# A change to a kernel

A Trainium2 kernel in Tile. Each change is traced through the code before it is run; then its result is given, and at the end why.

## The inputs

From the reference program:

~~~python
D_MODEL = 1024
BATCH = 1
SEQ = 256
DEPTH = 1
DEC_BATCH = 1
DEC_SEQ = 2048
PAST_LEN = 512
GRID_W = 64
N_HEADS = 4
HEAD_DIM = 64
V_DIM = 2 * HEAD_DIM
ATTN_WIDTH = N_HEADS * V_DIM
QK_WIDTH = N_HEADS * 2 * HEAD_DIM
N_FOUR_GROUPS = 4
FOUR_GROUP = 128
FOUR_WIDTH = N_FOUR_GROUPS * FOUR_GROUP
PROJ_WIDTH = 2 * QK_WIDTH + ATTN_WIDTH + FOUR_WIDTH
MIX_WIDTH = ATTN_WIDTH + FOUR_WIDTH
D_FF = 4 * D_MODEL
ROPE_BASE = 10000.0
ROPE_AXIS_DIM = HEAD_DIM // 2
Q_BLOCK = 128
EPS = 1e-6
kernel_name = "hybrid_diffattn_fnet_prefix_dit_step"
_drawn_inputs = setup_inputs
def setup_inputs(seed: int = 0) -> dict:
    key = jax.random.key(seed)
    ks = jax.random.split(key, 24)
    f32 = jnp.float32
    nrm = lambda k, shape, s: (jax.random.normal(k, shape, f32) * s)
    return {
        'x_prompt': nrm(ks[0], (BATCH, SEQ, D_MODEL), 1.0),
        'x_sample': nrm(ks[1], (DEC_BATCH, DEC_SEQ, D_MODEL), 1.0),
        'c': nrm(ks[2], (DEC_BATCH, D_MODEL), 1.0),
        'cache_k': nrm(ks[3], (DEC_BATCH, DEPTH, PAST_LEN, N_HEADS, 2, HEAD_DIM), 1.0),
        'cache_v': nrm(ks[4], (DEC_BATCH, DEPTH, PAST_LEN, N_HEADS, V_DIM), 1.0),
        'c_ctx': nrm(ks[5], (D_MODEL,), 1.0),
        'w_mod': nrm(ks[6], (DEPTH, D_MODEL, 6 * D_MODEL), 0.5 * D_MODEL ** -0.5),
        'b_mod': nrm(ks[7], (DEPTH, 6 * D_MODEL), 0.02),
        'norm1_g': 1.0 + nrm(ks[8], (DEPTH, D_MODEL), 0.02),
        'w_in': nrm(ks[9], (DEPTH, D_MODEL, PROJ_WIDTH), D_MODEL ** -0.5),
        'q_norm_g': 1.0 + nrm(ks[10], (DEPTH, HEAD_DIM), 0.02),
        'k_norm_g': 1.0 + nrm(ks[11], (DEPTH, HEAD_DIM), 0.02),
        'lambda_q1': nrm(ks[12], (DEPTH, HEAD_DIM), 0.1),
        'lambda_k1': nrm(ks[13], (DEPTH, HEAD_DIM), 0.1),
        'lambda_q2': nrm(ks[14], (DEPTH, HEAD_DIM), 0.1),
        'lambda_k2': nrm(ks[15], (DEPTH, HEAD_DIM), 0.1),
        'subln_g': 1.0 + nrm(ks[16], (DEPTH, V_DIM), 0.02),
        'w_four': nrm(ks[17], (DEPTH, N_FOUR_GROUPS, FOUR_GROUP, FOUR_GROUP), FOUR_GROUP ** -0.5),
        'w_out': nrm(ks[18], (DEPTH, MIX_WIDTH, D_MODEL), MIX_WIDTH ** -0.5),
        'norm2_g': 1.0 + nrm(ks[19], (DEPTH, D_MODEL), 0.02),
        'w1': nrm(ks[20], (DEPTH, D_MODEL, D_FF), D_MODEL ** -0.5),
        'w2': nrm(ks[21], (DEPTH, D_FF, D_MODEL), D_FF ** -0.5),
    }
def setup_inputs(seed=0):
    import zlib
    import numpy as np
    out = dict(_drawn_inputs(seed))
    spreads = {}
    factors = {'cache_k': 4.783,
     'cache_v': 4.024,
     'norm1_g': 3.117,
     'q_norm_g': 8.0,
     'k_norm_g': 2.759,
     'lambda_q1': 8.0,
     'lambda_k1': 3.667,
     'lambda_q2': 64.0,
     'lambda_k2': 8.0,
     'subln_g': 23.943,
     'norm2_g': 6.17}
    for name, (base, spread) in spreads.items():
        noise = np.random.default_rng([zlib.crc32(name.encode()), seed]).standard_normal(out[name].shape)
        drawn = base * np.exp(spread * noise) if base else spread * noise
        out[name] = __import__('jax').numpy.asarray(drawn.astype(out[name].dtype))
    for name, factor in factors.items():
        out[name] = (out[name] * factor).astype(out[name].dtype)
    return out
~~~

## The kernel

This version passes the check below. Parts that the changes do not touch are left out, as marked.

~~~python
import functools
import math
from contextlib import ExitStack
import numpy as np
import concourse.bass as bass
import concourse.tile as tile
from concourse import mybir
from concourse.masks import make_identity
F32 = mybir.dt.float32
F32R = mybir.dt.float32r
AF = mybir.ActivationFunctionType
ALU = mybir.AluOpType
# ... lines 13 to 15 left out
P = 128
# ... lines 17 to 20 left out
NT = NP + NS
PAST = 512
H = 4
# ... lines 24 to 27 left out
TSTEP, AVS = 5.2, 6
FULL = (4, 14)
PSCALE = 512 / math.sqrt(256 * 128)
def f32(ap):
    return ap.bitcast(F32)
def body(tc, a, out):
    nc = tc.nc
    ctx = ExitStack()
    with ctx:
# ... lines 37 to 46 left out
        kd = [scratch(f"kd{s}", [H, 2, P, NK[s]]) for s in range(2)]
        vd = [scratch(f"vd{s}", [H, P, NK[s] // P, 2, P]) for s in range(2)]
        qd = [scratch(f"qd{s}", [H, (NS, NP)[s] // 256, P, 2, 2, 256]) for s in range(2)]
        att = [scratch(f"att{i}", [512, 2 * P]) for i in range(NT // 256)]
        rsd = [scratch(f"rs{h}", [NT // 256, 256]) for h in range(H)]
# ... lines 52 to 55 left out
        hop = [[scratch(f"hd{p}_{b}", [P, 4, 384]) for b in range(3)] for p in range(8)]
# ... lines 57 to 110 left out
        def setup_gains(pool, lq):
# ... lines 112 to 119 left out
            nc.vector.tensor_reduce(ls, lq[:, 0:2, :], axis=AX.X, op=ALU.add)
# ... lines 121 to 142 left out
        def mod_group_v(t2, sums, gi, w):
            for s in range(2):
                acc = t2(f"macc{gi}_{s}")
                for k in range(KD):
# ... lines 147 to 149 left out
                    else:
                        nc.vector.scalar_tensor_tensor(acc, wk, sc, acc, op0=ALU.mult, op1=ALU.add)
                nc.vector.tensor_reduce(sums[:, gi % 4, s, :], acc.rearrange("p (c i) -> p c i", i=32), axis=AX.X, op=ALU.add,
                                        apply_transpose=True)
        FIN = {}
# ... lines 155 to 170 left out
        def gate_store(t2, pps, n):
            c0 = (16, 40)[n]
            pr = pps.tile([P, 512], F32, tag="pg", name=f"pgate{n}")
            gr = t2(f"gr{n}")
            nc.tensor.transpose(pr[0:16, 0:P], modc[:, c0:c0 + 8, :].rearrange("p k s -> p (k s)"), ident)
            nc.scalar.copy(gr[0:16, 0:P], pr[0:16, 0:P])
            for s in range(2):
                nc.scalar.dma_start(gates[n][s].rearrange("(k p) -> k p", p=P), gr[s:16:2, 0:P])
# ... lines 179 to 184 left out
        def norm_sq(pool, xt, nm):
# ... lines 186 to 188 left out
            nc.vector.tensor_scalar(ss, ss, 1.0 / D, EPS, op0=ALU.mult, op1=ALU.add)
# ... lines 190 to 194 left out
        def norm(pool, xt, nm, dst=None):
            norm_sq(pool, xt, nm)
            norm_scale(xt, dst)
        def mod_T(pool, pps, xn, scale, shift0, s, nm, bufs=1):
# ... lines 199 to 210 left out
        with ExitStack() as c1:
# ... lines 212 to 240 left out
            def squares(i, m):
# ... lines 242 to 246 left out
                nc.vector.tensor_reduce(ss[:, m * 8:m * 8 + 8], sq.rearrange("p (g d) -> p g d", d=64), axis=AX.X, op=ALU.add)
                c = slice(m * 8, m * 8 + 8)
                nc.vector.tensor_scalar(ss[:, c], ss[:, c], 1.0 / 64, EPS, op0=ALU.mult, op1=ALU.add)
# ... lines 250 to 294 left out
            def head_T(src, nm):
                pt = pp.tile([P, 4, P], F32, tag="pt", name=f"pt{nm}")
                for h in range(H):
# ... lines 298 to 302 left out
                return [f32(x).rearrange("p (h t) -> p h t", h=H) for x in (hi, lo)]
# ... lines 304 to 325 left out
            def v_split(s, kt, src, nm):
# ... lines 327 to 329 left out
                for x, t in enumerate((hi, lo)):
                    nc.sync.dma_start(vd[s][:, :, kt, x, :].rearrange("h p e -> p h e"), f32(t).rearrange("p (h e) -> p h e", h=H))
# ... lines 332 to 384 left out
            with tc.manual_schedule():
                with tc.tile_pool(name="p0r", bufs=3) as rows, tc.tile_pool(name="p0m", bufs=KD - 3, side="right") as more:
# ... lines 387 to 400 left out
                    for k in range(KD):
                        for gi, w in enumerate((512, 512, 256)):
                            nc.tensor.matmul(pr[gi][0:2, :w], cols[:, k:k + 9:8], wm[k][:, gi * 512:gi * 512 + w], start=(k == 0), stop=(k == KD - 1))
                        for s in range(2):
# ... lines 405 to 407 left out
                            else:
                                nc.vector.scalar_tensor_tensor(acc[s], wk, sc, acc[s], op0=ALU.mult, op1=ALU.add)
# ... lines 410 to 419 left out
                with tc.tile_pool(name="p0h", bufs=6, reuse_waits="tile") as halves:
# ... lines 421 to 440 left out
                    for s in range(2):
                        nc.vector.tensor_reduce(sums[:, s, :], acc[s].rearrange("p (c i) -> p c i", i=32), axis=AX.X, op=ALU.add,
# ... lines 443 to 459 left out
                    def h_first(b):
                        for k in range(4 * b, 4 * b + 4):
                            sc, sh, dst = scale1[:, k, 1:2], modc[:, k, 1:2], h0[b][:, k % 4, :]
                            if k in (2, 3):
                                nc.vector.tensor_scalar(dst, at0(k), sc, sh, op0=ALU.mult, op1=ALU.add)
# ... lines 465 to 634 left out
        with ExitStack() as c2:
# ... lines 636 to 724 left out
            REV = {}
            def reverse(n, t):
                d, T = DD[n], n // P // 2
                REV[n, t] = ps = pp.tile([P, 512], F32, tag="y", name=f"rev{n}_{t}", bufs=3)
                nc.tensor.matmul(ps, jm, d[2 * T - 1 - t], start=True, stop=t == 0)
                if t:
                    nc.tensor.matmul(ps, k0, d[2 * T - t], start=False, stop=True)
            def even_odd(n, t):
                if (n, t) not in REV:
                    reverse(n, t)
                d, T, ps = DD[n], n // P // 2, REV.pop((n, t))
# ... lines 736 to 738 left out
                if t == 0:
                    V.tensor_copy(o[0:1, :], d[T][0:1, :])
# ... lines 741 to 756 left out
            def after(*at_):
                for fn, *args in AFTER.get(at_, ()):
                    fn(*args)
            def head_T2(m, pt):
                for h in range(H):
                    nc.tensor.transpose(pt[:, h * P:h * P + P], qko[m][:, h * P:h * P + P], ident)
                return [f32(x).rearrange("p (h t) -> p h t", h=H) for x in split(pt, f"qkT{LAST}_{m}")]
# ... lines 764 to 838 left out
        with ExitStack() as c3_:
            aks = [kv_even.enter_context(tc.tile_pool(name="a_ke", bufs=1, side="right", reuse_waits="tile")),
                   c3_.enter_context(tc.tile_pool(name="a_ko", bufs=1, side="right", reuse_waits="tile"))]
            at = c3_.enter_context(tc.tile_pool(name="a_t", bufs=2, reuse_waits="tile"))
# ... lines 843 to 846 left out
            pS = c3_.enter_context(tc.tile_pool(name="a_ps", bufs=5, space=PSUM, reuse_waits="tile"))
# ... lines 848 to 879 left out
            class Group:
                def __init__(self, hd, g):
                    self.hd, self.g, self.nm = hd, g, f"{hd.nm}_{g}"
# ... lines 883 to 886 left out
                    self.edge = 20 * g - 1 if hd.h == hd.s == 0 and g < 2 else None
                    self.last = hd.h == H - 1 and g == NS // 256 - 1
                    self.drain = hd.h == H - 1 and g == NS // 256 - 2
                def qload(self):
                    self.Q = at.tile([P, 2, 2, 256], F32R, tag="Q", name=f"Q{self.nm}", bufs=3)
                    nc.sync.dma_start(f32(self.Q), qd[self.hd.s][self.hd.h, self.g])
                    if self.nm == "s0_0":
                        shift(at, 128, "a")
                    self.op = aks[0] if self.last else at
# ... lines 896 to 905 left out
                    return (pS if tag == "S" else pT).tile([P, 512], F32, tag=tag, name=nm)
                def fill(self, j, m, b):
                    if m == 0 and b == 0:
                        nm = f"{self.nm}_{j}"
                        self.mx[j] = at.tile([P, 2, 8], F32, tag="mx", name=f"mx{nm}", bufs=4)
                        self.sm[j] = at.tile([P, 2, 8], F32, tag="smx", name=f"sm{nm}", bufs=4)
                        self.tot[j] = at.tile([P, 4], F32, tag="tot", name=f"tot{nm}", bufs=4)
                    w = min(512, self.hd.nk - b * 512)
                    S = self.bank(f"S{self.nm}_{j}_{m}_{b}", "S")
                    for x in range(2):
                        nc.tensor.matmul(S[:, :w], self.Q[:, x, m, j * P:j * P + P], self.hd.KS[m][:, b * 512:b * 512 + w],
                                         start=(x == 0), stop=(x == 1))
                    self.S[j, m, b] = S[:, :w]
                def rowmax(self, j, m, b):
                    nc.vector.tensor_reduce(self.mx[j][:, m, b:b + 1], self.S[j, m, b], axis=AX.X, op=ALU.max)
                def comb(self, j, m):
                    nc.vector.tensor_reduce(self.mx[j][:, m, 6:7], self.mx[j][:, m, 0:self.hd.nbk], axis=AX.X, op=ALU.max, negate=True)
                def exp(self, j, m, b):
                    nk, nm = self.hd.nk, f"{self.nm}_{j}"
                    c0 = b * 512
                    S = self.S.pop((j, m, b))
                    w = S.shape[1]
                    if m == 0:
                        if b == 0:
                            self.p0[j] = ap.tile([P, nk], F32, tag="P0", name=f"P0{nm}")
                        dst = self.p0[j][:, c0:c0 + w]
                    else:
                        x = int(c0 >= PCUT)
                        if (j, x) not in self.p1:
                            self.p1[j, x] = at.tile([P, min(nk, (PCUT, 2560 - PCUT)[x])], F32, tag=f"P1{x}_{self.hd.s}", name=f"P1{nm}_{x}")
                        dst = self.p1[j, x][:, c0 - x * PCUT:c0 - x * PCUT + w]
                    nc.scalar.activation(dst, S, AF.Exp, bias=self.mx[j][:, m, 6:7], accum_out=self.sm[j][:, m, b:b + 1])
                def combine(self, j):
                    nk, tot = self.hd.nk, self.tot[j]
                    nc.vector.tensor_reduce(tot[:, 0:2], self.sm[j][:, :, 0:self.hd.nbk], axis=AX.X, op=ALU.add)
                    nc.vector.reciprocal(tot[:, 2:3], tot[:, 1:2])
                    nc.gpsimd.tensor_scalar(tot[:, 3:4], tot[:, 0:1], tot[:, 2:3], nlam, op0=ALU.mult, op1=ALU.mult)
                    nc.gpsimd.tensor_scalar(self.s0e[:, j:j + 1], tot[:, 0:1], tot[:, 0:1], EPS, op0=ALU.mult, op1=ALU.mult)
                    for x in range(2):
                        lo, hi = (512 if j and self.last else 0, PCUT)[x], min(nk, (PCUT, 2560)[x])
                        if hi <= lo:
                            continue
                        p = self.p1[j, x][:, lo - x * PCUT:hi - x * PCUT]
                        d = self.p0[j][:, lo:hi]
                        nc.gpsimd.tensor_scalar(p, p, tot[:, 3:4], 0.0, op0=ALU.mult, op1=ALU.add)
                        nc.gpsimd.tensor_add(d, d, p)
                def combine_v(self, j):
                    d = self.p0[j][:, 0:512]
                    nc.vector.scalar_tensor_tensor(d, self.p1[j, 0][:, 0:512], self.tot[j][:, 3:4], d, op0=ALU.mult, op1=ALU.add)
                def tr(self, kb):
                    if not kb:
                        self.edge = -1 if self.last else None
                    if self.drain and kb == 10:
                        self.edge = -1
                    pt = self.bank(f"pt{self.nm}_{kb}", "pt")
                    for t in range(2):
                        for j in range(2):
                            c = (t * 2 + j) * P
                            nc.tensor.transpose(pt[:, c:c + P], self.p0[j][:, (kb + t) * P:(kb + t + 1) * P], ident)
                    self.pt[kb] = pt
                def ah(self, kb):
                    full = kb in self.hd.vf
                    t = at.tile([P, 512], F32 if full else F32R, tag="af" if full else "ah", name=f"ah{self.nm}_{kb}", bufs=2 if full else 4)
                    (nc.vector.tensor_copy if self.drain and kb == FULL[0] else nc.scalar.copy)(t, self.pt[kb])
                    self.A[kb] = [t]
                def al(self, kb):
                    t = at.tile([P, 512], F32R, tag="al", name=f"al{self.nm}_{kb}", bufs=4)
                    nc.vector.tensor_sub(t, self.pt[kb], f32(self.A[kb][0]))
                    self.A[kb].append(t)
                def mul(self, kb):
                    if self.po is None:
                        self.po = PRO()
                    A = self.A.pop(kb)
                    for t in range(2):
                        c = slice(t * 256, t * 256 + 256)
                        first = self.nmul == 0
                        self.nmul += 1
                        last = self.nmul == self.hd.nkt
                        if len(A) == 1:
                            x = P if kb in self.half and not t else 0
                            nc.tensor.matmul(self.po[:, x:256], self.hd.vf[kb][:, t, :], A[0][:, t * 256 + x:t * 256 + 256], start=first, stop=last)
                        else:
                            mm3(self.po[:, 0:256], self.hd.V[:, kb + t, 0, :], self.hd.V[:, kb + t, 1, :], A[0][:, c], A[1][:, c], first, last)
                def mul_part(self, kb):
                    self.half.append(kb)
                    nc.tensor.matmul(self.po[:, 0:P], self.hd.vf[kb][:, 0, :], self.A[kb][0][:, 0:P], start=False, stop=False)
                def o1(self):
# ... lines 993 to 999 stand in the diff
                        nc.tensor.matmul(PRO()[:, 256 + 2 * self.hd.s + j:257 + 2 * self.hd.s + j], self.osq[:, j * P:j * P + P], ones, start=True, stop=True)
                def o5(self):
                    self.oss = self.op.tile([P, 4], F32, tag="oss", name=f"oss{self.nm}")
                    nc.vector.scalar_tensor_tensor(self.oss[:, 0:2], PRO()[:, 256 + 2 * self.hd.s:258 + 2 * self.hd.s], 1.0 / P, self.s0e, op0=ALU.mult, op1=ALU.add)
                def opow(self):
                    pow_mhalf(self.oss[:, 2:4], self.oss[:, 0:2], 2)
                def place(self):
# ... lines 1007 to 1020 stand in the diff
                    super().qload()
                    self.tl = [at.tile([P, 10], F32, tag="tlp", name=f"tl{self.nm}_{j}") for j in range(2)]
                def scores(self, j, m):
                    for x in range(2):
                        nc.tensor.matmul(PRO()[:, 256:512], self.Q[:, x, m, j * P:j * P + P], self.hd.KS[m],
                                         start=False, stop=(x == 1), skip_group_check=True)
                def rowmax(self, j, m):
                    nc.vector.tensor_reduce(self.tl[j][:, m:m + 1], PRO()[:, 256:512], axis=AX.X, op=ALU.max, negate=True)
                def exp(self, j, m):
                    d = at.tile([P, 256], F32, tag=f"P{m}_1", name=f"P{m}{self.nm}_{j}", bufs=2 - m)
                    (self.p1 if m else self.p0)[j] = d
                    nc.scalar.activation(d, PRO()[:, 256:512], AF.Exp, bias=self.tl[j][:, m:m + 1], accum_out=self.tl[j][:, 2 + m:3 + m])
                def combine(self, j):
                    t, p = self.tl[j], self.p1[j]
                    nc.vector.reciprocal(t[:, 4:5], t[:, 3:4])
                    nc.gpsimd.tensor_scalar(t[:, 5:6], t[:, 2:3], t[:, 4:5], nlam, op0=ALU.mult, op1=ALU.mult)
                    nc.gpsimd.tensor_scalar(self.s0e[:, j:j + 1], t[:, 2:3], t[:, 2:3], EPS, op0=ALU.mult, op1=ALU.mult)
                    nc.gpsimd.tensor_scalar(p, p, t[:, 5:6], 0.0, op0=ALU.mult, op1=ALU.add)
                    nc.gpsimd.tensor_add(self.p0[j], self.p0[j], p)
                def ah(self):
                    t = at.tile([P, 512], F32R, tag="ahp", name=f"ah{self.nm}", bufs=1)
                    nc.scalar.copy(t, self.pt[0])
                    self.A[0] = [t]
                def al(self):
                    t = at.tile([P, 512], F32R, tag="alp", name=f"al{self.nm}", bufs=1)
                    nc.vector.tensor_sub(t, self.pt[0], f32(self.A[0][0]))
                    self.A[0].append(t)
                def mul(self):
                    (ah, al), V = self.A[0], self.hd.V
                    for t in range(2):
                        c = slice(t * 256, t * 256 + 256)
                        for n, (l, r) in enumerate(((0, ah), (1, ah), (0, al))):
                            nc.tensor.matmul(PRO()[:, 256:512], V[:, t, l, :], r[:, c], start=False, stop=(t == 1 and n == 2), skip_group_check=True)
                def o1(self):
                    self.oT = self.op.tile([P, 256], F32, tag="oT", name=f"oT{self.nm}", bufs=2)
                    nc.scalar.copy(self.oT, PRO()[:, 256:512])
            ev = []
            def add(t, fn, *args):
                ev.append((t, len(ev), fn, args))
            T = TSTEP
            u = T / 5.0
            def load_wout():
                ak = aks[0]
                wv = a["w_out"][0].rearrange("(k p) n -> p k n", p=P)
                ts = [ak.tile([P, NK[0]], F32R, tag=f"KS{m}_0", name=f"wout{m}") for m in range(2)]
                ts.append(ak.tile([P, NK[0] // P, 2, P], F32R, tag="V_0", name="wout2").rearrange("p t x e -> p (t x e)"))
                for n, k in ((0, 0), (0, 1), (1, 2), (1, 3), (2, 4), (2, 5), (2, 6), (2, 7)):
                    w = f32(ts[n])[:, k % 2 * D:k % 2 * D + D] if n < 2 else f32(ts[n])[:, (k - 4) * D:(k - 3) * D]
                    nc.sync.dma_start(w, wv[:, k, :])
                    WOUT.append(w)
                MIX0.append(f32(ts[2])[:, 4 * D:5 * D].rearrange("p (k t) -> p k t", t=P))
                nc.sync.dma_start(MIX0[0][:, 4:8, :], four[:, 0:P].rearrange("(k p) t -> p k t", p=P))
            def mix0_load():
                nc.sync.dma_start(MIX0[0][:, 0:4, :], att[0][:, 0:P].rearrange("(k p) t -> p k t", p=P))
            for h in range(H):
                hd, hp = Head(0, h), Head(1, h)
                base = h * 32 * T
                add(base - 18 * T + 0.7 if h else -3.04 * T, hd.load_k)
                add(base - 14 * T + 0.7 if h else 0.9 * T, hd.load_v)
                add(base + 2 * T + 0.7, hp.load_k)
                add(base + 2 * T + 0.71, hp.load_v)
                gp = Prompt(hp, 0)
                G = [base + (AVS + 4 * g) * T for g in range(8)]
                add(G[1] - 3 * T, gp.qload)
                for j in range(2):
                    for m in range(2):
                        for t, fn in ((0.4, gp.scores), (0.85, gp.rowmax), (2.7, gp.exp)):
# ... lines 1088 to 1095 stand in the diff
                    add(base - (4 if h or g > 1 else 3) * T + 0.6 * u if base else -3.03 * T, gr.qload)
                    for st in range(4):
                        j, m = divmod(st, 2)
                        t0 = base + st * T
                        for b in range(hd.nbk):
                            add(t0 - T + (0.76 + 0.66 * b) * u, gr.fill, j, m, b)
                            add(t0 - T + (1.26 + 0.66 * b) * u, gr.rowmax, j, m, b)
                            add(t0 + 0.66 * b * u, gr.exp, j, m, b)
                        add(t0 - 0.45 * u, gr.comb, j, m)
                        if m:
                            add(t0 + (4.5 if gr.last and j else 5.9) * u, gr.combine, j)
                            if gr.last and j:
                                add(t0 + T + 5.3 * u, gr.combine_v, j)
                    kbs = list(range(0, hd.nkt, 2))
                    for q in range(4):
                        w = base + (AVS + q) * T
                        if q % 2 == 0:
                            order = [kbs.pop(0) for _ in range(2)]
                            tr_t, ah_t, al_t = [0.7, 2.2], [3.3, 3.8], [4.6, 5.2]
                        else:
                            order = [kbs.pop(0) for _ in range(3)]
                            tr_t, ah_t, al_t = [0.7, 2.2, 3.86], [3.3, 3.8, 4.4], [None, 4.6, 5.2]
                        for n, kb in enumerate(order):
                            add(w + tr_t[n] * u, gr.tr, kb)
                            add(w + (2.0 if gr.drain and kb == FULL[0] else ah_t[n]) * u, gr.ah, kb)
                            if al_t[n]:
                                add(w + al_t[n] * u, gr.al, kb)
                            add(w + T + (3.9 + 0.01 * n) * u, gr.mul, kb)
# ... lines 1124 to 1137 stand in the diff
        ORDER = (1, 6, 2, 7, 5, 4, 3)
        NF = DFF // P // 2
        w1s = a["w1"][0].rearrange("(k p) f -> p k f", p=P)
        RAW, HR = {}, {}
        def bf(q):
            b, f = divmod(q, NF)
            return b, (NF - 1 - f if b % 2 else f)
        def raw(nm, src):
            t = ms1.tile([P, 512], F32, tag="raw", name=nm, bufs=8)
            nc.sync.dma_start(t.rearrange("p (k f) -> p k f", f=src.shape[-1]) if len(src.shape) == 3 else t, src)
            return t
        def w_load(q):
            RAW[q] = {}
            for n in range(2):
                c0 = n * (DFF // 2) + bf(q)[1] * P
                for m in range(2):
                    nm = f"a{n + 1}{m + 1}"
                    RAW[q][nm] = raw(f"{nm}_{q}", w1s[:, 4 * m:4 * m + 4, c0:c0 + P])
        def hr_load(nm, src):
            t = ms1.tile([P, 4, 384], F32, tag="hr", name=nm, bufs=3)
            nc.sync.dma_start(t, src)
            return t
        def h_load(b, p):
            HR[b, p] = hr_load(f"hr{b}_{p}", hop[p][b])
        OPB, AHEAD = 9, 6
        PO = (1, 2, 6, 7, 5, 3, 4)
        w2s = a["w2"][0].rearrange("(n k p) o -> p n k o", p=P, k=16)
        TR, TO, SR, SO, own = {}, {}, {}, {}, {}
        def op(nm, shared=True):
            if shared:
                return [ms2.tile([P, 512], F32R, tag=f"op{x}", name=f"op{x}{nm}", bufs=OPB) for x in "hl"]
            return [own["wk"].tile([P, 512], F32R, tag=f"t{x}", name=f"t{x}{nm}", bufs=16 + AHEAD - OPB) for x in "hl"]
        def t_load(n):
            p, k = PO[n // 16], n % 16
            TR[n] = []
            for rc in {1: (11,), 2: (21,), 3: (22,), 5: (0,), 7: (1,), 6: (2,), 4: (2, 21)}[p]:
                r, c = divmod(rc, 10)
                src = w2s[:, r - 1, k, (c - 1) * 512:c * 512] if r else tsum[k][:, c]
                TR[n].append(raw(f"b{rc}_{n}", src))
        def t_prep(n):
            src, *more = TR.pop(n)
            for t in more:
                nc.vector.tensor_sub(src, src, t)
            hi, lo = op(f"T{n}", n % (16 + AHEAD) < OPB)
            nc.scalar.copy(hi, src)
            nc.vector.tensor_sub(lo, src, f32(hi))
            TO[n] = hi, lo
        def s_load(m):
            i, r = divmod(m, 12)
            b, c = divmod(r, 4)
            SR[m] = hr_load(f"sr{m}", sop[PO[i]][b][:, 4 * c:4 * c + 4, :])
        def s_prep(m):
            src = SR[m // 2][:, m % 2 * 2:m % 2 * 2 + 2, :]
            pool, bufs = (ms2s, 2) if m % 3 < 2 else (own["t6"], 1)
            hi, lo = (pool.tile([P, 2, 384], F32R, tag=f"s{x}", name=f"s{x}{m}", bufs=bufs) for x in "hl")
            nc.scalar.copy(hi, src)
            nc.vector.tensor_sub(lo, src, f32(hi))
            SO[m] = hi, lo
        LEAD = 4
        NQ = 3 * NF
        TSETS = [b * NF + q for b, q0, w in ((0, 4, 5), (1, 1, 6), (2, 1, 5)) for q in range(q0, q0 + 2 * w, 2)]
        ITEMS = []
        for q in range(NQ):
            ITEMS += [(q, 1), (q, 6)] + ([(q - 1, 3)] if q else []) + [(q, 2), (q, 7), (q, 5), (q, 4)]
        ITEMS.append((NQ - 1, 3))
        def wset(q):
            return q - 1 if q and q % NF == 0 else q
        WO5, HO, LO, hp = {}, {}, [], {}
        LEFT = {1: "a11", 2: "a12", 3: "s4", 4: "a22", 5: "s1", 6: "s2", 7: "s3"}
        def w_cast(n):
            if n < len(ITEMS):
                q, p = wset(ITEMS[n][0]), ITEMS[n][1]
                if (q, p) not in WO5:
                    WO5[q, p] = op(f"W{q}_{p}")
                    nc.scalar.copy(WO5[q, p][0], RAW[q][LEFT[p]])
                    LO.append((q, p))
        def w_low():
            for q, p in LO:
                hi, lo = WO5[q, p]
                nc.vector.tensor_sub(lo, RAW[q][LEFT[p]], f32(hi))
# ... lines 1218 to 1274 left out
        with c3o, ExitStack() as c4, ExitStack() as c4x, ExitStack() as c4w:
            tm = c4.enter_context(tc.tile_pool(name="o_m", bufs=2, reuse_waits="tile"))
            wl1 = c4.enter_context(tc.tile_pool(name="o_wl", bufs=1, reuse_waits="tile"))
            t4 = c4.enter_context(tc.tile_pool(name="o_t", bufs=2, reuse_waits="tile"))
# ... lines 1279 to 1288 left out
            def w_split(hf, k0=0, k1=KD):
                c = slice(hf * 512, hf * 512 + 512)
                wh, wl = WO[hf]
                for k in range(k0, k1):
                    if k < H:
# ... lines 1294 to 1344 left out
            def finish(i):
# ... lines 1346 to 1356 left out
                T = [t4.tile([P, 4, P], F32, tag="ht", name=f"ht{n}_{t}", bufs=6) for n in range(4)]
                nc.gpsimd.tensor_sub(T[0], b12, b11)
                nc.gpsimd.tensor_sub(T[1], b22, T[0])
                nc.gpsimd.tensor_sub(T[2], b22, b12)
                nc.gpsimd.tensor_sub(T[3], T[1], b21)
                for p, src in ((1, b11), (6, T[1]), (2, b21), (7, T[2]), (5, T[0]), (4, T[3]), (3, b22)):
                    nc.sync.dma_start(hop[p][b][:, :, c], src)
            with tc.manual_schedule():
# ... lines 1365 to 1375 left out
                for fn in LASTO[:2]:
                    fn()
                w_split(1, 4)
                out_mm(s0, 1, 2, 4)
                for fn in LASTO[2:]:
                    fn()
# ... lines 1382 to 1437 left out
        with c5r, ExitStack() as c5:
            hp.update((p, c5.enter_context(tc.tile_pool(name=f"m_h{p}", bufs=1, reuse_waits="tile"))) for p in (3, 4, 5, 7, 2))
# ... lines 1440 to 1517 left out
            FIN = {}
            def flat(nm):
                return ms1.tile([P, 4, 384], F32, tag="hr", name=nm, bufs=3).rearrange("p a b -> p (a b)")
            def fin_norm():
# ... lines 1522 to 1526 left out
                nc.vector.tensor_scalar(fss[:, 2:3], fss[:, 2:3], 1.0 / D, EPS, op0=ALU.mult, op1=ALU.add)
# ... lines 1528 to 1547 left out
            def fin_sums(n):
                b11, b21, b12, b22 = FIN["a"][:, 0], FIN["a"][:, 1], FIN["h"][:, 0:4, :], FIN["h"][:, 4:8, :]
                if n == 0:
                    T = FIN["T"] = flat("tf").rearrange("p (n k t) -> p n k t", n=3, t=P)
                    nc.vector.tensor_sub(T[:, 0], b12, b11)
                    nc.vector.tensor_sub(T[:, 1], b22, T[:, 0])
                else:
                    T = FIN["T"]
                    nc.vector.tensor_sub(b12, b22, b12)
                    nc.vector.tensor_sub(T[:, 2], T[:, 1], b21)
                    FIN["t"] = ((5, T[:, 0]), (6, T[:, 1]), (7, b12), (4, T[:, 2]), (3, b22))
# ... lines 1559 to 1561 left out
            FINISH = {10: (fin_norm, ()), 12: (fin_scale, ()), 13: (fin_T, (0,)), 14: (fin_T, (1,)), 15: (fin_T, (2,)),
# ... lines 1563 to 1565 left out
            with tc.manual_schedule():
                for n, (q, p) in enumerate(ITEMS):
# ... lines 1568 to 1589 left out
                    fn, args = FINISH.get(n, (None, ()))
                    if fn:
                        fn(*args)
# ... lines 1593 to 1808 left out
~~~

## The check

Each version is built for the chip and then run in the instruction-level simulator with its race detector on. The run must end, and the outputs must be finite and agree with the reference within bounds. A version can fail by a data race, a semaphore race, a deadlock, NaN or inf, wrong values, a read of memory that it has not written, or a refusal by the build. The simulator fills memory that was never written with NaN and refuses most reads of bytes that still belong to an earlier tile. Tile gives a tile its slot at its first write; tiles of one tag take their slots in the order in which the code first writes them, while other ready work may be reordered; a deadlock over slots is found when the kernel is built.

## Change 1, to the kernel above

~~~diff
--- before.py
+++ after.py
@@ -993,7 +993,7 @@
                     self.oT = self.op.tile([P, 256], F32, tag="oT", name=f"oT{self.nm}", bufs=1 if self.last else 2)
                     nc.scalar.copy(self.oT, self.po[:, 0:256])
                 def oq(self):
-                    self.osq = self.op.tile([P, 256], F32, tag="rb", name=f"osq{self.nm}", bufs=2)
+                    self.osq = self.op.tile([P, 256], F32, tag="P1_1" if self.hd.s else "osq", name=f"osq{self.nm}", bufs=1)
                     nc.scalar.activation(self.osq, PRO()[:, 256 * self.hd.s:256 * self.hd.s + 256], AF.Square)
                 def o2(self):
                     for j in range(2):
@@ -1007,14 +1007,17 @@
                     return nc.gpsimd if self.last else nc.sync, self.hd.tok0 // 2 + self.g
                 def o6(self):
                     q, n = self.place()
-                    q.dma_start(rsd[self.hd.h][n].rearrange("(j p) -> p j", p=P), self.oss[:, 2:4])
+                    q.dma_start(rsd[self.hd.h][n].rearrange("(p j) -> p j", j=2), self.oss[:, 2:4])
                 def o7(self):
                     q, n = self.place()
-                    self.rb = self.op.tile([P, 256], F32, tag="rb", name=f"rb{self.nm}", bufs=2)
+                    self.rb = self.op.tile([P, 256], F32, tag="P0_1" if self.hd.s else "rb", name=f"rb{self.nm}", bufs=2 if self.hd.s else 1)
                     q.dma_start(self.rb, rsd[self.hd.h][n:n + 1].partition_broadcast(P).rearrange("p o d -> p (o d)"))
                 def o8(self):
                     q, n = self.place()
-                    nc.gpsimd.tensor_mul(self.oT, self.oT, self.rb)
+                    v = self.oT.rearrange("p (j t) -> p j t", j=2)
+                    nc.gpsimd.tensor_mul(v, v, self.rb.rearrange("p (t j) -> p j t", j=2))
+                def o9(self):
+                    q, n = self.place()
                     q.dma_start(att[n][self.hd.hc], self.oT)
             class Prompt(Group):
                 def qload(self):
@@ -1088,8 +1091,8 @@
                             add(G[1 + 2 * j + m] + t * u, fn, j, m)
                     add(G[2 + 2 * j] + 8 * u, gp.combine, j)
                 for t, fn, *args in ((0.25, gp.tr, 0), (0.9, gp.ah), (1.4, gp.al), (17.0, gp.mul), (20.85, gp.oq), (21.3, gp.o1),
-                                     (28.61, gp.o2), (30.3, gp.o5), (35.25, gp.opow), (37.0, gp.o6), (41.0, gp.o7),
-                                     (45.25 if h == H - 1 else 55.25, gp.o8)):
+                                     (28.61, gp.o2), (30.3, gp.o5), (35.25, gp.opow), (38.0, gp.o6), (43.5, gp.o7),
+                                     (51.3, gp.o8), (54.0, gp.o9)):
                     add(G[5] + t * u, fn, *args)
                 for g in range(hd.ng):
                     gr = Group(hd, g)
@@ -1124,14 +1127,14 @@
                             if q == 3 and not n:
                                 add(w + 3.95 * u, gr.mul_part, kb)
                     w = base + (AVS + 5) * T + 1.0 * u
-                    for t, fn in ((0, gr.oq), (0.4, gr.o1), (2.6, gr.o2), (4.25, gr.o5), (9.2, gr.opow), (11.0, gr.o6), (14.0, gr.o7), (19.2, gr.o8)):
+                    for t, fn in ((0, gr.oq), (0.4, gr.o1), (2.6, gr.o2), (4.25, gr.o5), (9.2, gr.opow), (12.0, gr.o6), (17.5, gr.o7), (25.2, gr.o8), (28.0, gr.o9)):
                         if gr.last and t > 1:
                             LASTO.append(fn)
                         else:
                             add(w + t * u, fn)
                     base += 4 * T
             add(base - 16 * T, load_wout)
-            add(base + (AVS - 2) * T + 0.7 * u, mix0_load)
+            add(base + (AVS - 1) * T + 0.7 * u, mix0_load)
             with tc.manual_schedule():
                 for _, _, fn, args in sorted(ev, key=lambda e: (e[0], e[1])):
                     fn(*args)
~~~

### Trace

1. The diff, hunk by hunk.
 - `oq`: `osq` leaves tag "rb" (bufs 2). It takes "P1_1" for s=1 and a new tag "osq" for s=0, with bufs=1 in both cases.
 - `o6`: the DRAM row of `rsd` becomes `(p j)` with j=2.
 - `o7`: `rb` takes tag "P0_1" (bufs 2) for s=1 and "rb" (bufs 1) for s=0.
 - `o8`: only the GpSimd multiply remains, through `(j t)` and `(t j)` views. The new `o9` issues the DMA of `oT` to `att`.
 - Prompt times: o6 goes 37.0 to 38.0, o7 41.0 to 43.5, o8 45.25/55.25 to 51.3, and o9 is added at 54.0.
 - Group times: o6 goes 11 to 12, o7 14 to 17.5, o8 19.2 to 25.2, and o9 is added at 28.0. For the last group `LASTO` gains an entry. `mix0_load` moves T later.

2. Layout of `rsd`. `oss[:, 2:4]` holds, at partition p and column j, the value for token j*128+p. `rearrange("(p j) -> p j", j=2)` stores it at DRAM index 2p+j. `o7` broadcasts the row, so `rb[:, 2t+j]` is that value. In `o8`, `oT` is viewed as [P, 2, 128] with element j*128+t, and `self.rb.rearrange("p (t j) -> p j t", j=2)` gives index 2t+j at (j, t). The two match. All operands are SBUF F32 on GpSimd, the input and output views of `oT` are identical, and the shapes agree. The values close correctly.

3. Tag "P1_1". Prompt `exp` makes `tag=f"P{m}_1"`, with `bufs=2 - m`: P0_1 has 2 slots and P1_1 has 1. The shape is [P,256], the same as `osq` and `rb`. Group `exp` for s=0 uses "P10_0" and "P11_0", so it does not share them. Does `oq` wait on a reader issued later? With T = 5u, G[5] = base+26T = base+130u. The last P1_1 tile is read by `gp.combine(1)` at G[4]+8u = base+118u. `oq` is at 150.85 and `o2` reads at 158.61. The next head's first P1_1 write is at G[2]+2.7u of a base 160u later, which is 232.7. This closes.

4. Tag "P0_1". The two `p0` tiles are last read by `gp.tr` at 130.25. `rb` is loaded at 173.5 and read by `o8` at 181.3. The next head's first P0_1 is at 160+50+2.7 = 212.7. This closes as well.

5. Tags "osq" and "rb" for s=0, one slot each. For group g, w = base + 20g u + 11T + u = base + (56+20g)u. `osq` lives from w to w+2.6, and the next starts at w+20. `rb` lives from w+17.5 to w+25.2, and the next starts at w+37.5. Both fit in one slot. Total growth is nil: two 1 KiB slots under "rb" become one each.

6. Tag "oT" keeps bufs=2 in pool `at`, though its last reader has moved. Group `o1` writes it at w+0.4, and the last read was `o8`'s DMA at w+19.2; it is now `o9` at w+28. Groups alone:
 - g=0 lives 56.4 to 84, g=1 76.4 to 104, g=2 starts at 96.4.
 - Two are alive at most, so two slots serve.

7. The question is whether the prompt's `oT` shares those slots. `Prompt.o1` has `self.oT = self.op.tile([P, 256], F32, tag="oT", ..., bufs=2)`. For `Prompt(hp, 0)`, `self.last` needs g == NS//256-1. `for g in range(hd.ng)` with `G = [... for g in range(8)]` and AV slots for 2048 sample tokens make that 7, and the prompt's g is 0. So `self.op` is `at`, the same pool and tag. Its life is 130+21.3 = 151.3 to 130+54 = 184.

8. Head 0, in units of u past base:
 - g=3: `o1` 116.4, `o9` 144.
 - g=4: w=136, `o1` 136.4, `o8` 161.2, `o9` 164.
 - prompt: `o1` 151.3, `o9` 184. At 151.3 g=3 is released, so the prompt takes its slot.
 - g=5: w=156, `o1` 156.4. The slots are held by g=4 (until 164) and by the prompt (until 184).
 
 Three tiles are alive and there are two slots.

9. As a cross-check against the version that passes: g=4 ended with `o8` at 136+19.2 = 155.2, just before 156.4. The prompt of heads 0 to 2 ended at 185.25. g=5 ended at 175.2, before g=6's 176.4. Never more than two were alive, so the count agrees with bufs=2 there, and the old offset 19.2 sits 1.2u inside the limit. The move to 28 breaks that by 7.6u.

10. Could reordering free the slot? Everything runs in `with tc.manual_schedule(): for ... in sorted(ev, ...): fn(*args)`, so the traced order is the sorted order. `nc.scalar.copy(self.oT, self.po[:, 0:256])` of g=5 needs the slot of g=4. That slot is released by g=4's `q.dma_start(att[n][self.hd.hc], self.oT)`, traced later.
 Would the engines get past it? The DMA follows g=4's `o8` on GpSimd at 161.2. In front of that on GpSimd stands `combine(1)` of the group with base 140 at 140+15+5.9 = 160.9. It reads `sm` sums from exps at 155+0.66b, the last b=4 at 157.64 on ScalarE. ScalarE is strict FIFO by the Trainium skill's TensorE page, so those exps stand behind the g=5 copy at 156.4. The ring is: the copy waits for g=4's DMA, the DMA for the GpSimd multiply, the multiply for the combine ahead of it, the combine for an exp, and the exp for the copy. The ring is closed in the order that `manual_schedule` fixes.

11. Remaining places. `LASTO` receives o2, o5, opow, o6, o7, o8 and o9. `LASTO[:2]` is still o2 and o5, and `LASTO[2:]` takes in the new `o9`, so none is lost. The last group's `oT` has bufs=1 in `aks[0]` and one user. `mix0_load` reads `att[0]` in DRAM after the writes traced earlier: head 3, g=0 stores at 96T+84u = 564u and `mix0_load` is at 128T+5T+0.7u = 665.7u. The order is right whichever index `tok0` gives the first sample or prompt group: the prompt's store is at 480+184 = 664, before 665.7, which explains the move.

12. Weighing. The layout change, the new tags and the `LASTO` split hold. The lifetime of `oT` does not: two slots serve three live tiles in head 0 when group 5 reaches `o1`, certain in the fixed order. Slot waits keep the write from racing, so neither a race nor wrong data results; the forecast is a cycle over a slot, met when the kernel is built.

Verdict before the run: it deadlocks (chance of passing: 4 in 100).

### Result

The version deadlocked.

~~~text
DeadlockException: Deadlock detected!
Tile oTs0_5_7343 (needed by I-7344, InstTensorCopy from kernel.py::994) is waiting for a slot of tag 'oT' of pool 'a_t' (bufs=2); all of that tag's slots are held by oTp0_0_7273, oTs0_4_7045.
Tile Ss1_0_0_0_3_7360 (needed by I-7361, InstMatmult from kernel.py::916) is waiting for a slot of tag 'S' of pool 'a_ps' (bufs=5); all of that tag's slots are held by Ss0_7_1_1_3_7291, Ss0_7_1_1_4_7297, Ss1_0_0_0_0_7335, Ss1_0_0_0_1_7345, Ss1_0_0_0_2_7350.
If the tiles on a line above must be live at the same time, raise bufs= for their tag or give some of them another tag.
  line 1807, in kernel: with tile.TileContext(nc, schedule_with_timeline_sim=True) as tc:
~~~

## Trying a fix

Steps 8 and 10 found it: `oTs0_5_7343` is group 5's copy, and `oTp0_0_7273` and `oTs0_4_7045` are the prompt's and group 4's tiles. The tag 'S' line follows, its exps standing behind that copy. The prompt's `oT` needs another slot; "P0_1" has one free.

~~~diff
--- before.py
+++ after.py
@@ -1056,5 +1056,5 @@
                             nc.tensor.matmul(PRO()[:, 256:512], V[:, t, l, :], r[:, c], start=False, stop=(t == 1 and n == 2), skip_group_check=True)
                 def o1(self):
-                    self.oT = self.op.tile([P, 256], F32, tag="oT", name=f"oT{self.nm}", bufs=2)
+                    self.oT = self.op.tile([P, 256], F32, tag="P0_1", name=f"oT{self.nm}", bufs=2)
                     nc.scalar.copy(self.oT, PRO()[:, 256:512])
             ev = []
~~~

Groups alone hold two "oT" slots at most. In "P0_1" both prompt tiles are dead after 130.25u; `oT` enters at 151.3u, `rb` at 173.5u, and both end by 184u, before the next head's 212.7u. Shape and pool match, so no space is added. The remaining risk is a second fault hidden behind the deadlock, likely only in left-out lines that load `att`. Chance of passing: 87 in 100.

The patched version passed the check.

The run confirms that moving the prompt's `oT` to "P0_1" cures the slot cycle for the check; the patched version was not run on a chip. No part of the change is taken back. Given up is the slack in "P0_1": from 173.5u to 181.3u, where `o8` reads `rb` for the last time, both slots are held, and `oT` keeps one until 184u, which the next head's first write at 212.7u leaves room for. Three `bufs` for "oT" in both `o1` methods would also mend the count, for 1 KiB more per partition.

## Why change 1 failed

The rule, from the code and the message, is that once all of its tag's slots are held a tile waits until the last access to one of the old tiles, here its last reader, is done, and that, in a fixed order, if the last accesses to all of them are queued behind the waiting write, none ever is. Before the change `o8` was that last reader, at 19.2u in a group; group 4 let go 1.2u before group 5 asked, so two slots served groups and prompt together.

On a chip. The build stops while the instructions are being ordered, so no program exists and nothing reaches a chip.

The trace in hindsight. Steps 8 and 10 decided it: step 8 counts the three live tiles, and step 10 closes the ring through the exps, `combine`, `o8` and `o9`. Step 10 places all the exps that `combine(1)` needs behind the copy; by its own times only those of blocks 3 and 4, at 156.98u and 157.64u, come after 156.4u, which is enough for the ring. The message agrees: group 7's S tiles of just these two blocks still hold slots, beside three of the next head's group 0. The margin of 1.2u and the excess of 7.6u in step 9 hold when recounted.

Step 7 rested on the left-out value of NS, and step 10 on the left-out block count; the printed tile names bear out both. The patched version keeps the new `rsd` layout, the "P0_1", "P1_1", "osq" and "rb" tags, the `LASTO` entry and `mix0_load`, and passes with them, which supports steps 2 to 5 and 11 for the simulator.

To carry over. When a change delays the last reader of a tile in a hand-timed schedule, recount the live tiles of its tag over every class that allocates from it, here groups and prompt together. Then check whether the releasing instruction is queued behind work that depends on the waiting write.
